# A change to a kernel

A Trainium2 kernel in raw Bass. Each change is traced through the code before it is run; then its result is given, and at the end why.

## The inputs

From the reference program:

~~~python
D_MODEL = 2048
BATCH = 1
SEQ = 256
DEPTH = 2
HEAD_DIM = 128
ATTN_HEADS = 12
ATTN_WIDTH = ATTN_HEADS * HEAD_DIM
DILATION_PATTERNS = ((128, 1), (512, 4), (2048, 16))
ATTN_BLOCK = 128
CONV_WIDTH = 1536
CONV_KERNEL = 3
RET_HEADS = 12
RET_HEAD_DIM = 128
RET_WIDTH = RET_HEADS * RET_HEAD_DIM
RET_CHUNK = 128
ROPE_BASE = 10000.0
NORM_EPS = 1e-6
IN_WIDTHS = (ATTN_WIDTH, ATTN_WIDTH, ATTN_WIDTH, ATTN_WIDTH,
             CONV_WIDTH, CONV_WIDTH, CONV_WIDTH, CONV_WIDTH,
             RET_WIDTH, RET_WIDTH, RET_WIDTH, RET_WIDTH,
             D_MODEL, D_MODEL, D_MODEL)
N_IN = sum(IN_WIDTHS)
kernel_name = "hybrid_dilated_conv_retention_gated_merge"
_drawn_inputs = setup_inputs
def setup_inputs(seed: int = 0) -> dict:
    key = jax.random.key(seed)
    ks = jax.random.split(key, 11)
    f32 = jnp.float32
    x = jax.random.normal(ks[0], (BATCH, SEQ, D_MODEL), f32)
    pre_norm_g = 1.0 + 0.1 * jax.random.normal(ks[1], (DEPTH, D_MODEL), f32)
    post_norm_g = 1.0 + 0.1 * jax.random.normal(ks[2], (DEPTH, D_MODEL), f32)
    w_in = jax.random.normal(ks[3], (DEPTH, D_MODEL, N_IN), f32) * (D_MODEL ** -0.5)
    conv_w = jax.random.normal(ks[4], (DEPTH, CONV_KERNEL, CONV_WIDTH), f32) * (CONV_KERNEL ** -0.5)
    conv_b = 0.02 * jax.random.normal(ks[5], (DEPTH, CONV_WIDTH), f32)
    w_branch_a = jax.random.normal(ks[6], (DEPTH, ATTN_WIDTH, D_MODEL), f32) * (ATTN_WIDTH ** -0.5)
    w_branch_c = jax.random.normal(ks[7], (DEPTH, CONV_WIDTH, D_MODEL), f32) * (CONV_WIDTH ** -0.5)
    w_branch_r = jax.random.normal(ks[8], (DEPTH, RET_WIDTH, D_MODEL), f32) * (RET_WIDTH ** -0.5)
    w_out = jax.random.normal(ks[9], (DEPTH, D_MODEL, D_MODEL), f32) * (D_MODEL ** -0.5)
    return {"x": x, "pre_norm_g": pre_norm_g, "post_norm_g": post_norm_g, "w_in": w_in,
            "conv_w": conv_w, "conv_b": conv_b, "w_branch_a": w_branch_a,
            "w_branch_c": w_branch_c, "w_branch_r": w_branch_r, "w_out": w_out}
def setup_inputs(seed=0):
    import zlib
    import numpy as np
    out = dict(_drawn_inputs(seed))
    spreads = {}
    factors = {'conv_b': 3.398}
    for name, (base, spread) in spreads.items():
        noise = np.random.default_rng([zlib.crc32(name.encode()), seed]).standard_normal(out[name].shape)
        drawn = base * np.exp(spread * noise) if base else spread * noise
        out[name] = __import__('jax').numpy.asarray(drawn.astype(out[name].dtype))
    for name, factor in factors.items():
        out[name] = (out[name] * factor).astype(out[name].dtype)
    return out
~~~

## The kernel

This version passes the check below. Parts that the changes do not touch are left out, as marked.

~~~python
import math
from contextlib import ExitStack
import numpy as np
import concourse.bass as bass
from concourse import mybir
F32 = mybir.dt.float32
F32R = mybir.dt.float32r
ALU = mybir.AluOpType
ACT = mybir.ActivationFunctionType
AX_X = mybir.AxisListType.X
P = 128
DEPTH = 2
D_MODEL = 2048
SEQ = 256
TILES = SEQ // P
# ... lines 16 to 20 left out
COLS = 512
HPB = COLS // P
GROUPS = WIDTH // COLS
OUT_BLOCKS = D_MODEL // COLS
KT = D_MODEL // P
KT_MIX = WIDTH // P
CHUNK = 4
HALF = 2
RAW_SLOTS = 5
SPLIT_SLOTS = 4
SIDE_BANKS = 4
MIXERS = ("attention", "conv", "retention")
# ... lines 33 to 39 stand in the diff
PLAIN_TAIL = tuple(("gate", j) for j in range(OUT_BLOCKS)) + tuple(("branch", j) for j in range(OUT_BLOCKS))
TAIL = {"attention": PLAIN_TAIL, "conv": PLAIN_TAIL, "retention": PLAIN_TAIL}
PAIRED_GATES = {"attention": (2,), "conv": (2,), "retention": (2,)}
# ... lines 43 to 46 left out
for _name, _n in CONST_PARTS:
    CONST_AT[_name] = (CONST_COLS, CONST_COLS + _n)
    CONST_COLS += _n
PARAM_COLS = KT + 4 * KT_MIX
def layer_blocks():
    blocks = []
    for b, mixer in enumerate(MIXERS):
# ... lines 54 to 57 left out
        for kind, j in TAIL[mixer]:
# ... lines 59 to 65 left out
BLOCKS = layer_blocks()
NBLOCKS = len(BLOCKS)
PER_BLOCK_GROUP = len(ROLES["attention"])
MIXER_BLOCKS = PER_BLOCK_GROUP * GROUPS + 2 * OUT_BLOCKS
BLOCK_NO = {b[3]: n for n, b in enumerate(BLOCKS)}
def gate_block(mixer, j):
# ... lines 72 to 88 stand in the diff
    while n < NBLOCKS:
        if n in PAIRS:
            at = [2 * CHUNK, 2 * CHUNK]
# ... lines 92 to 102 left out
UNITS = layer_units()
HALVES = len(UNITS)
def touches(n, unit):
    kind, m, _at = unit
    return m == n if kind == "half" else n in (m, m + 1)
FIRST_HALF = [min(h for h, u in enumerate(UNITS) if touches(n, u)) for n in range(NBLOCKS)] + [HALVES]
LAST_HALF = [max(h for h, u in enumerate(UNITS) if touches(n, u)) for n in range(NBLOCKS)]
UNIT_AT = {u: h for h, u in enumerate(UNITS)}
FIRST_NORMAL = [min(h for h, u in enumerate(UNITS) if u[:2] == ("half", n)) for n in range(NBLOCKS)]
PAIRED = 2
PAIR_CHUNKS = PAIRED * KT // CHUNK
CROSSED = PAIRED * CHUNK // HALF
# ... lines 115 to 118 left out
    i, part = (h % PAIRED, h // PAIRED) if h < CROSSED else divmod(h, CHUNK // HALF)
# ... lines 120 to 130 left out
CHUNK_LIST = layer_chunks()
# ... lines 132 to 136 left out
    kind, n, at = place(l, h)
# ... lines 138 to 145 left out
    before = sum(s == step for s in PAIR_ORDER[:SUMS[kind][0]])
# ... lines 147 to 169 left out
SLOT_OF = raw_slots()
AHEAD = SPLIT_SLOTS
# ... lines 172 to 182 left out
B = KT // HALF
SQ = 32
QUADS = P // SQ
TURNS = ((0, 3), (3, 6), (6, 9), (9, 12), (12, 14), (14, 16))
STARTS = [0]
for _kind, _n, _at in UNITS:
# ... lines 189 to 225 stand in the diff
MERGE_AT = [LAST_HALF[branch_block("retention", j)] + 1 for j in range(OUT_BLOCKS)]
MERGE_DUE = {MERGE_AT[j] + 2: j for j in range(MERGE_TURNED, OUT_BLOCKS)}
MERGE_DRAIN_DUE = {h + AHEAD: j for h, j in MERGE_DUE.items()}
MERGE_TURN_DUE = {MERGE_AT[j] + i + AHEAD: (j, i) for j in range(MERGE_TURNED) for i in range(len(TURNS))}
# ... lines 230 to 234 left out
    for h, (kind, n, at) in enumerate(UNITS):
        if kind in ("p1", "q5") and at == 0:
            steps.append(("pair", kind, n))
        for what, mixer, g in PE_DUE.get(h, []):
# ... lines 239 to 242 left out
SIDE_LIST = side_list()
SIDE_STEPS = len(SIDE_LIST)
STEP = {key: m for m, key in enumerate(SIDE_LIST)}
READY_STEPS = [sum(key[0] != "pair" for key in SIDE_LIST[:m]) for m in range(SIDE_STEPS + 1)]
FORMS = {"p6": 0, "q3": 1, "p7": 2, "q5": 3}
# ... lines 248 to 252 left out
def build(nc, x, xT, w_in, w_attention, w_conv, w_retention, w_out, post_g, params, consts, out):
    weights = {
        "w_in": w_in.rearrange("l (k p) n -> p (l k) n", p=P),
        "attention": w_attention.rearrange("l (k p) n -> p (l k) n", p=P),
        "conv": w_conv.rearrange("l (k p) n -> p (l k) n", p=P),
        "retention": w_retention.rearrange("l (k p) n -> p (l k) n", p=P),
# ... lines 259 to 264 stand in the diff
        def sb(name, shape, dt=F32):
            return ctx.enter_context(nc.sbuf_tensor(name, shape, dt))
        def sem(name):
            return ctx.enter_context(nc.semaphore(name))
# ... lines 269 to 275 left out
        merged = sb("merged", [P, TILES, D_MODEL])
        gates = sb("gates", [P, TILES, D_MODEL])
        vq_sb = sb("vq_sb", [P, 2, TILES, COLS])
        v_sb, q_sb = vq_sb[:, 0], vq_sb[:, 1]
        post_gain = vq_sb[:, :, :, :].rearrange("p a t c -> p (a t c)")
        k_sb = sb("k_sb", [P, TILES, COLS])
        z_sb = sb("z_sb", [P, TILES, COLS])
        qT = sb("qT", [P, HPB, SEQ])
        kT = sb("kT", [P, HPB, SEQ])
        probs = sb("probs", [P, HPB, 3 * P])
        probsT = sb("probsT", [P, HPB, 3 * P])
        prodT = probsT[:, :, 0:2 + SEQ]
        sh_lead = sb("sh_lead", [P, len(FORMS), CHUNK, P], F32R)
        sh_trail = sb("sh_trail", [P, len(FORMS), CHUNK, P], F32R)
# ... lines 290 to 294 left out
        def const(name):
            a, b = CONST_AT[name]
            return cst[:, a:b]
        ident = const("ident")
        gamma_q = const("gamma_q").rearrange("p (h t) -> p h t", t=TILES)
        gamma_v = const("gamma_v").rearrange("p (h t) -> p h t", t=TILES)
        rope = {n: const(n).rearrange("p (t f) -> p t f", t=TILES) for n in ("cos", "sin", "neg_sin")}
        xT_sb = merged[:, :, :].rearrange("p t c -> p (t c)").rearrange("p (k s) -> p k s", s=SEQ)
        forms = merged[:, 0, :].rearrange("p (f k s) -> p f k s", f=len(FORMS), k=CHUNK)
# ... lines 304 to 310 left out
        x_ssq, x_sum, x_rstd, x_sq = stat[:, 56:64], stat[:, 0:2], stat[:, 2:4], stat[:, 4:6]
        y_sum, y_rstd = stat[:, 12:14], stat[:, 14:16]
        y_ssq = [stat[:, 64 + 8 * t:64 + 8 * t + OUT_BLOCKS + 1] for t in range(TILES)]
        neg_max, row_sum, row_inv = stat[:, 16:24], stat[:, 24:32], stat[:, 32:40]
# ... lines 315 to 320 stand in the diff
        trail_ready = sem("trail_ready")
        half_done = sem("half_done")
        evicted = [sem(f"evicted{i}") for i in range(2)]
        side_ready = sem("side_ready")
        drained = [sem(f"drained{i}") for i in range(SIDE_BANKS)]
# ... lines 326 to 334 left out
        tables_in = sem("tables_in")
        residual_in = [sem(f"residual_in{j}") for j in range(OUT_BLOCKS)]
        zeroed = sem("zeroed")
        post_gain_in = sem("post_gain_in")
# ... lines 339 to 344 left out
        x_rstd_ready = sem("x_rstd_ready")
        x_lead = sem("x_lead")
        sig_ready = sem("sig_ready")
        rotated = sem("rotated")
        maxes = sem("maxes")
        neg_max_ready = sem("neg_max_ready")
        exp_ready = sem("exp_ready")
        inv_ready = sem("inv_ready")
        conv_steps = sem("conv_steps")
        conv_gated = sem("conv_gated")
# ... lines 355 to 362 stand in the diff
        probs_turned = sem("probs_turned")
# ... lines 364 to 371 left out
        merged_ready = sem("merged_ready")
        merged_turned = sem("merged_turned")
        merged_trail = sem("merged_trail")
        y_squared = sem("y_squared")
        y_sum_ready = sem("y_sum_ready")
        y_rstd_ready = sem("y_rstd_ready")
        residual_out = sem("residual_out")
        output_out = sem("output_out")
        summed = sem("summed")
        form_summed = sem("form_summed")
        form_lead = sem("form_lead")
        form_trail = sem("form_trail")
        pair_copied = sem("pair_copied")
        pair_rest = sem("pair_rest")
# ... lines 386 to 395 left out
        def done_block(l, n):
            if l == 0 and n < PAIRED:
                return done_half(l, max(h for h in range(FIRST_HALF[PAIRED]) if place(l, h)[1] == n))
            return done_half(l, LAST_HALF[n])
        def done_product(l, kind, n):
            return done_half(l, UNIT_AT[kind, n, CHUNK // HALF - 1])
        def moved_out(l, n):
            return evicted[n % 2], l * (TILES * NBLOCKS // 2) + TILES * (n // 2 + 2)
# ... lines 404 to 407 left out
        def bank_no(l, m):
            return step_no(l, m) % SIDE_BANKS
        def step_ready(l, m):
            return side_ready, l * READY_STEPS[SIDE_STEPS] + READY_STEPS[m] - X_STEPS + 1
        def step_drained(l, m):
            return drained[bank_no(l, m)], step_no(l, m) // SIDE_BANKS + 2
# ... lines 414 to 424 left out
        group_no = {(m, g): GROUPS * i + g for i, m in enumerate(MIXERS) for g in range(GROUPS)}
        sig_tiles = count(sig_ready, TILES * 3 * GROUPS)
        rotated_tiles = count(rotated, 2 * TILES * GROUPS)
        lead_steps = count(out_lead, TILES * 3 * GROUPS + TILES * OUT_BLOCKS)
# ... lines 429 to 435 stand in the diff
                return z_turned, l * 3 * GROUPS + group_no[mixer, g] + 1
# ... lines 437 to 442 stand in the diff
        def pair_no(l, n):
# ... lines 444 to 454 stand in the diff
            return STEP["merge", j, t]
# ... lines 456 to 459 left out
        def bank(n, t):
            return ps[2 * (n % 2) + t]
        def side(l, m):
            return ps[4 + bank_no(l, m)]
# ... lines 464 to 473 left out
        def quads(tile, t):
            return by_quad(tile)[:, :, t]
        def head_quads(tile, t, h):
            return by_quad(tile)[:, :, t, h]
        def cut(ap):
            return ap.rearrange("p (h j a) -> p j h a", h=HPB, j=QUADS)
        def cut_head(ap):
            return ap.rearrange("p (j a) -> p j a", j=QUADS)
        def heads4(ap):
            return ap.rearrange("p (h c) -> p h c", h=HPB)
# ... lines 484 to 577 left out
        def _(pe):
            def transposes(l, m, sources):
                pe.wait_ge(*side_bank_free(l, m))
                for i, s in enumerate(sources):
# ... lines 582 to 588 stand in the diff
                    for h in range(HPB):
                        s = STEP["scores", mixer, g, h]
# ... lines 591 to 595 left out
                        else:
                            pe.matmul(side(l, s)[:, 0:SEQ], kT[:, h, 0:P], qT[:, h, :], start=True, stop=True)
# ... lines 598 to 604 stand in the diff
                    else:
                        for i in range(HPB):
                            pe.wait_ge(*step_drained(l, STEP["scores", mixer, g, i]))
# ... lines 608 to 747 left out
        def _(act):
# ... lines 749 to 767 left out
            def evict(l, n):
                kind, mixer, role, j = BLOCKS[n][3]
                if n == 0:
                    act.wait_ge(x_rstd_ready, l + 1)
# ... lines 772 to 778 stand in the diff
                            act.wait_ge(*step_ready(l, STEP["values", "attention", before, HPB // 2 - 1]))
                        for t in range(TILES):
# ... lines 781 to 792 left out
                elif kind == "gate" and n in PAIR_OF:
                    act.wait_ge(*moved_out(l, n))
                    for t in range(TILES):
                        cols = slice(COLS * j, COLS * (j + 1))
                        act.activation(gates[:, t, cols], gates[:, t, cols], ACT.Sigmoid,
                                       scale=x_rstd[:, t:t + 1]).then_inc(gate_ready, 1)
# ... lines 799 to 804 stand in the diff
                        act.activation(gates[:, t, COLS * j:COLS * (j + 1)], bank(n, t)[:, :],
                                       ACT.Sigmoid, scale=x_rstd[:, t:t + 1]).then_inc(evicted[n % 2], 1)
# ... lines 807 to 809 left out
                        square_y(l, n, t)
            def pair_copy(l, what, n):
# ... lines 812 to 818 stand in the diff
                elif what == "p1" and MIXERS.index(mixer) == 1:
                    for before in range(j, j + 2):
                        act.wait_ge(*moved_out(l, branch_block(MIXERS[0], before)))
# ... lines 822 to 835 left out
            def square_y(l, n, t):
                j = BLOCKS[n][3][3]
                act.activation(z_sb[:, t, :], bank(n, t)[:, :], ACT.Square, scale=D_MODEL ** -0.5,
                               accum_out=y_ssq[t][:, j:j + 1]).then_inc(y_squared, 1)
            def lead_of_step(l, s, dst):
# ... lines 841 to 847 stand in the diff
                        act.wait_ge(*step_drained(l, STEP["values", mixer, g, i]))
                elif what == "z" and mixer == "conv":
                    act.wait_ge(conv_gated, l * (TILES * GROUPS) + TILES * (g + 1))
                elif what == "z":
                    act.wait_ge(ret_gated, l * GROUPS + (g + 1))
                elif mixer == "retention":
# ... lines 854 to 865 stand in the diff
                for j in range(QUADS):
                    act.dma_start(tile[SQ * j:SQ * (j + 1), :].rearrange("b (i c) -> b i c", i=QUADS),
                                  rows[j]).then_inc(back[to], 16)
            def side_work(l, what, mixer, g):
                if what.endswith("_away"):
# ... lines 871 to 882 stand in the diff
                    s0 = STEP["values", mixer, g, 0]
                    for i in range(HPB // 2):
                        act.wait_ge(*step_drained(l, s0 + i))
                    act.activation(q_sb[:, :, :].rearrange("p a c -> p (a c)"),
                                   ret_o.rearrange("p h t e -> p (h t e)"), ACT.Square).then_inc(o_squared, 1)
                elif what == "out":
                    if mixer != "conv":
                        act.wait_ge(*turned(l, "z", mixer, g))
                    for t in range(TILES):
                        dst = oT_lead[:, HPB * g:HPB * (g + 1), tok(t)]
                        if mixer == "conv":
                            act.wait_ge(conv_product, l * (TILES * GROUPS) + TILES * g + t + 1)
                        act.activation(dst, out_source(mixer, t), ACT.Copy).then_inc(out_lead, 1)
# ... lines 896 to 994 left out
        def _(dve):
# ... lines 996 to 1056 left out
            def rotate(l, n, g, role):
                dst = q_sb if role == "q" else k_sb
                dve.wait_ge(*done_block(l, n))
                for t in range(TILES):
                    src = bank(n, t)[:, :].rearrange("p (h s f) -> p h s f", h=HPB, s=2)
                    sin_part = work2[:, 1, :].rearrange("p (h s f) -> p h s f", h=HPB, s=2)
                    if t > 0:
                        dve.wait_ge(*rotated_tiles(l, TILES * (2 * g + "qk".index(role)) + t))
                    for s in range(2):
                        table = rope["neg_sin" if s == 0 else "sin"][:, t, :]
                        dve.scalar_tensor_tensor(sin_part[:, :, s, :], src[:, :, 1 - s, :], x_rstd[:, t:t + 1],
                                                 table.unsqueeze(1).to_broadcast((P, HPB, 64)),
                                                 ALU.mult, ALU.mult)
                    cos = rope["cos"][:, t, :].unsqueeze(1).to_broadcast((P, 2 * HPB, 64))
                    dve.scalar_tensor_tensor(
                        work2[:, 0, :].rearrange("p (h f) -> p h f", f=64),
                        bank(n, t)[:, :].rearrange("p (h f) -> p h f", f=64), x_rstd[:, t:t + 1], cos,
                        ALU.mult, ALU.mult).then_inc(evicted[n % 2], 1)
                    dve.wait_ge(evicted[n % 2], l * (TILES * NBLOCKS // 2) + (TILES * (n // 2 + 1) + t + 1))
                    dve.tensor_tensor(quads(dst, t), cut(work2[:, 0, :]), cut(work2[:, 1, :]),
                                      ALU.add).then_inc(rotated, 1)
# ... lines 1078 to 1136 left out
            def gain_y(l, n, t):
                j = BLOCKS[n][3][3]
                cols = slice(COLS * j, COLS * (j + 1))
                dve.tensor_tensor(merged[:, t, cols], bank(n, t)[:, :], post_gain[:, cols],
                                  ALU.mult).then_inc(evicted[n % 2], 1)
            def mean_y(l, t):
                dve.wait_ge(y_squared, l * (TILES * OUT_BLOCKS) + TILES * (OUT_BLOCKS - 1) + t + 1)
                dve.tensor_reduce(y_sum[:, t:t + 1], y_ssq[t], AX_X, ALU.add).then_inc(y_sum_ready, 1)
            def trail_of_step(l, s, lead_count, lead, dst):
                dve.wait_ge(*lead_steps(l, lead_count))
# ... lines 1147 to 1174 stand in the diff
                    dve.wait_ge(inv_ready, 2 * (l * GROUPS + g) + 1)
                    dve.tensor_tensor(row_inv.rearrange("p (h t) -> p h t", t=TILES),
                                      row_inv.rearrange("p (h t) -> p h t", t=TILES),
                                      x_rstd.unsqueeze(1).to_broadcast((P, HPB, TILES)), ALU.mult).then_inc(inv_ready, 1)
# ... lines 1179 to 1185 stand in the diff
                            for t in range(TILES):
                                h = 2 * i + hh
                                last = dve.scalar_tensor_tensor(
# ... lines 1189 to 1201 left out
                elif what == "norm":
                    dve.wait_ge(o_squared, l * GROUPS + (g + 1))
                    dve.tensor_reduce(o_ssq, q_sb[:, :, :].rearrange("p a (b e) -> p (a b) e", e=P), AX_X,
# ... lines 1205 to 1211 stand in the diff
                                head_quads(z_sb, t, h), cut_head(ret_o[:, h, t, :]),
                                o_rstd[:, TILES * h + t:TILES * h + t + 1], head_quads(z_sb, t, h),
# ... lines 1214 to 1221 stand in the diff
                elif what in ("conv0", "conv1", "conv2"):
# ... lines 1223 to 1252 left out
            def turn_back(l, what, mixer, g):
                src = {"q": q_sb, "k": k_sb, "prod": q_sb, "z": z_sb}[what]
                if what == "prod":
                    dst, done = prodT[:, :, 2:], prod_turned
                else:
                    dst, done = {"q": (qT, q_turned), "k": (kT, k_turned), "z": (zT(mixer), z_turned)}[what]
                if what == "prod" and g == 0:
                    dve.memset(prodT[:, :, 0:2], 0.0)
                before = l * 3 * GROUPS + group_no[mixer, 0 if what == "q" else g]
                if before > 0:
                    dve.wait_ge(out_trail, TILES * before)
                to = "q" if what == "prod" else what
                dve.wait_ge(back[to], 16 * QUADS * trips(l, to, mixer, g))
                squares = src.rearrange("p t c -> p (t c)").rearrange("p (i t h a) -> p t h i a", i=QUADS, t=TILES, h=HPB)
# ... lines 1267 to 1286 stand in the diff
                for i in range(HPB):
                    k = HPB * j + i
                    last = dve.scalar_tensor_tensor(hT_trail[:, k, tok(t)], side(l, m)[:, head(i)],
# ... lines 1290 to 1404 left out
    log_count = np.where(held > 0, np.log(np.maximum(held, 1.0)), -1e30)
    causal = (tk >= tq).astype(np.float64)
# ... lines 1407 to 1414 left out
    by_tile = lambda a: a.reshape(TILES, P, -1).transpose(1, 0, 2).reshape(P, -1)
    parts["cos"], parts["sin"] = by_tile(np.cos(angle)), by_tile(np.sin(angle))
# ... lines 1417 to 1445 left out
~~~

## The check

Each version is built for the chip and then run in the instruction-level simulator with its race detector on. The run must end, and the outputs must be finite and agree with the reference within bounds. A version can fail by a data race, a semaphore race, a deadlock, NaN or inf, wrong values, a read of memory that it has not written, or a refusal by the build. The simulator fills memory that was never written with NaN and refuses most reads of bytes that still belong to an earlier tile. The race detector takes semaphore waits and drains, with what follows from them, as order. Queue order serves between TensorE's matmuls and transposes, except in the row-tile case below; on another engine it does not order a compute instruction's write after an earlier compute instruction's read, whatever the distance. It also counts as data races, when nothing orders them, two engines on one PSUM bank and 32-partition quadrant, reads included; two matmuls from different row tiles of one tiling mode into one bank and quadrant; and two Pool instructions in which different Q7 cores both read or both write the same 16 partitions, the cores being counted from each operand's start partition. A wait on an engine's compute instruction covers its earlier compute instructions. Most reads of SBUF or PSUM bytes last written under another tensor's name are refused, padding included.

## Change 1, to the kernel above

~~~diff
--- before.py
+++ after.py
@@ -33,7 +33,7 @@
 SECTION = {"attention": {"q": 0, "k": 1, "v": 2, "z": 3},
            "conv": {"u": 4, "b": 5, "c": 6, "z": 7},
            "retention": {"q": 8, "k": 9, "v": 10, "z": 11}}
-ROLES = {"attention": "vqkz", "conv": "zbuc", "retention": "vqkz"}
+ROLES = {"attention": "qkzv", "conv": "zbuc", "retention": "vqkz"}
 GATES_AT = 12 * GROUPS
 X_STEPS = TILES * KT // HPB
 MERGE_TURNED = 2
@@ -72,17 +72,20 @@
     return BLOCK_NO["gate", mixer, "", j]
 def branch_block(mixer, j):
     return BLOCK_NO["branch", mixer, "", j]
+def role_block(mixer, role, g):
+    return BLOCK_NO["mix", mixer, role, g]
 def first_block(mixer, g):
     return MIXER_BLOCKS * MIXERS.index(mixer) + PER_BLOCK_GROUP * g
 PAIRS = sorted([gate_block(m, j) for m in MIXERS for j in PAIRED_GATES[m]]
-               + [first_block("conv", g) + 2 for g in range(GROUPS)])
+               + [first_block("conv", g) + 2 for g in range(GROUPS)]
+               + [first_block("attention", g) for g in range(1, GROUPS)])
 GATE_PAIRS = [n for n in PAIRS if BLOCKS[n][3][0] == "gate"]
 PAIR_OF = {n + i: n for n in PAIRS for i in range(2)}
 PRODUCTS = {"p1": ((0, 0), None), "q5": ((0, 0), (1, 0)), "p6": ((0, 0), (1, 1)), "p7": ((1, 0), (1, 1)),
             "q3": ((1, 1), None), "p2": ((0, 1), None), "q4": ((0, 0), (0, 1))}
 PAIR_ORDER = ("p1", 0, "q3", 0, "q5", 0, "p2", 0, "p6", 1, "p7", 1, "q4", 1, 1)
 PAIR_CHUNK_ORDER = ((0, 0), (0, 2), (1, 0), (1, 1), (0, 3), (0, 1), (1, 2), (1, 3))
-SUMS = {"q5": (1, "p1"), "p7": (3, None), "p6": (5, "q5"), "q4": (9, "p6")}
+SUMS = {"q5": (1, "p1"), "p7": (3, None), "p6": (5, "q5"), "q4": (10, "p6")}
 P2_LAST = PAIR_ORDER.index("p2") > max(i for i, step in enumerate(PAIR_ORDER) if step == 0)
 def layer_units():
     units, n = [], 0
@@ -189,37 +192,35 @@
     STARTS.append(STARTS[-1] + (1 if _kind in PRODUCTS else TILES))
 def unit_after(n, at):
     return next(h for h in range(HALVES) if STARTS[h] >= STARTS[FIRST_HALF[n]] + TILES * at)
+COUNTED_FROM = {"attention": 2, "conv": 0, "retention": 0}
 def due(table, offset=0):
     out = {}
     for mixer, whats in table.items():
         for g in range(GROUPS):
             for what, at in whats:
-                out.setdefault(unit_after(first_block(mixer, g), at) + offset, []).append((what, mixer, g))
+                h = unit_after(first_block(mixer, g) + COUNTED_FROM[mixer], at)
+                out.setdefault(h + offset, []).append((what, mixer, g))
     return out
-def pieces(what, at):
-    return [(what + str(i), at + i) for i in range(len(TURNS))]
 PE_DUE = due({
-    "attention": [("scores", 4 * B), ("values", 5 * B + 3)],
+    "attention": [("scores", 5), ("values", 2 * B + 4.5)],
     "conv": [],
     "retention": [("scores", 3 * B + 7), ("values", 4 * B + 3)]})
 ACT_DUE = due({
-    "attention": [("q_away", 2 * B - 1), ("q_back", 2 * B + 1), ("k_away", 3 * B - 1), ("k_back", 3 * B + 1),
-                  ("exp", 4 * B + 1), ("z_away", 5 * B + 4), ("z_back", 6 * B + 4), ("out", 6 * B + 6.5)],
+    "attention": [("q_scale", -2), ("q_away", -2), ("q_back", 0), ("k_scale", 0), ("k_away", 0), ("k_back", 2),
+                  ("exp0", 6), ("p0_away", 6), ("exp1", 6), ("p1_away", 6), ("p0_back", 8), ("p1_back", 9),
+                  ("z_away", 2 * B + 6), ("z_back", 2 * B + 8), ("out", 2 * B + 11)],
     "conv": [("z_away", 2 * B + 10.5), ("z_back", 2 * B + 13.5), ("prod_away", 2 * B + 15), ("prod_back", 2 * B + 17),
              ("out", 2 * B + 23)],
     "retention": [("q_away", 2 * B + 1), ("q_back", 2 * B + 3), ("k_away", 3 * B + 1), ("k_back", 3 * B + 3),
                   ("square", 4 * B + 3), ("z_away", 4 * B + 6), ("z_back", 4 * B + 8), ("out", 5 * B + 3)]}, AHEAD)
 DVE_DUE = due({
-    "attention": [("q", 2 * B + 4), ("k", 3 * B + 4), ("scores", 4 * B), ("sums", 4 * B + 2)]
-                 + pieces("probs", 4 * B + 3) + [("values", 5 * B + 3), ("z", 6 * B + 6), ("out", 6 * B + 7)],
+    "attention": [("q", 3), ("k", 4), ("scores", 5), ("sums", 7), ("p0", 11), ("p1", 12),
+                  ("values", 2 * B + 4.5), ("z", 2 * B + 10.5), ("out", 2 * B + 12)],
     "conv": [("gate", 2 * B + 10), ("z", 2 * B + 17), ("prod", 2 * B + 20), ("conv0", 2 * B + 20), ("conv1", 2 * B + 21),
              ("conv2", 2 * B + 22), ("product", 2 * B + 23), ("out", 2 * B + 24)],
     "retention": [("q", 2 * B + 6), ("k", 3 * B + 5), ("scores", 3 * B + 7), ("values", 4 * B + 3),
                   ("norm", 4 * B + 4), ("gate", 4 * B + 5), ("z", 5 * B + 2), ("out", 5 * B + 4)]}, AHEAD)
 EVICT_DUE = {LAST_HALF[n] + AHEAD: n for n in range(NBLOCKS - 1)}
-VALUES_LATE = 4
-for _n in [first_block("attention", g) for g in range(1, GROUPS)]:
-    EVICT_DUE[LAST_HALF[_n] + AHEAD + VALUES_LATE] = EVICT_DUE.pop(LAST_HALF[_n] + AHEAD)
 SQUARES_FROM = B + 3
 X_AFTER = {5: (0, 1), 6: (2, 3)}
 EVICT_DUE[SQUARES_FROM + OUT_BLOCKS + 2] = EVICT_DUE.pop(LAST_HALF[0] + AHEAD)
@@ -259,6 +260,8 @@
         "w_out": w_out.rearrange("l (k p) n -> p (l k) n", p=P),
     }
     bounce = {what: nc.dram_tensor(f"bounce_{what}", (P, TILES * COLS), F32).ap() for what in ("q", "k", "z")}
+    for what in ("p0", "p1"):
+        bounce[what] = nc.dram_tensor(f"bounce_{what}", (P, HPB // 2 * 3 * P), F32).ap()
     x_rows = x.rearrange("(t p) d -> p t d", p=P)
     out_rows = out.rearrange("(t p) d -> p t d", p=P)
     with ExitStack() as ctx:
@@ -315,6 +318,7 @@
         o_ssq, o_rstd = stat[:, 40:48], stat[:, 48:56]
         work = probs[:, :, :].rearrange("p h c -> p (h c)")
         work2 = work[:, 0:2 * COLS].rearrange("p (s c) -> p s c", s=2)
+        spare = gates[:, 0, 0:HPB * 3 * P].rearrange("p (s c) -> p s c", s=2)
         ret_o = work[:, 0:HPB * TILES * P].rearrange("p (h t e) -> p h t e", h=HPB, t=TILES)
         raw_in = [sem(f"raw_in{i}") for i in range(RAW_SLOTS)]
         lead_ready = sem("lead_ready")
@@ -355,8 +359,10 @@
         out_trail = sem("out_trail")
         conv_product = sem("conv_product")
         conv_joined = sem("conv_joined")
-        away = {what: sem(what + "_away") for what in ("q", "k", "z")}
-        back = {what: sem(what + "_back") for what in ("q", "k", "z")}
+        away = {what: sem(what + "_away") for what in ("q", "k", "z", "p0", "p1")}
+        back = {what: sem(what + "_back") for what in ("q", "k", "z", "p0", "p1")}
+        q_scaled = sem("q_scaled")
+        k_scaled = sem("k_scaled")
         q_turned = sem("q_turned")
         k_turned = sem("k_turned")
         prod_turned = sem("prod_turned")
@@ -429,7 +435,7 @@
         merged_tiles = count(merged_ready, 2 * TILES * OUT_BLOCKS)
         def turned(l, what, mixer, g):
             if what == "probs":
-                return probs_turned, len(TURNS) * (l * GROUPS + g + 1)
+                return probs_turned, 2 * (l * GROUPS + g + 1)
             if what == "prod":
                 return prod_turned, l * GROUPS + g + 1
             if what == "z":
@@ -437,6 +443,8 @@
             i = GROUPS * (mixer == "retention") + g
             return {"q": q_turned, "k": k_turned}[what], l * 2 * GROUPS + i + 1
         def trips(l, what, mixer, g):
+            if what in ("p0", "p1"):
+                return l * GROUPS + g + 1
             if what == "k":
                 return l * 2 * GROUPS + GROUPS * (mixer == "retention") + g + 1
             return l * 3 * GROUPS + group_no[mixer, g] + 1
@@ -444,11 +452,13 @@
             return l * len(PAIRS) + PAIRS.index(n)
         def gate_sigmoids(l, n):
             return gate_ready, TILES * (2 * (l * len(GATE_PAIRS) + GATE_PAIRS.index(PAIR_OF[n])) + n - PAIR_OF[n] + 1)
+        def scaled(l, role, g):
+            return {"q": q_scaled, "k": k_scaled}[role], TILES * (l * (GROUPS - 1) + g)
         def pair_tile(n, i, t):
-            kind, _mixer, _role, j = BLOCKS[n][3]
+            kind, mixer, _role, j = BLOCKS[n][3]
             if kind == "gate":
                 return gates[:, t, COLS * (j + i):COLS * (j + i + 1)]
-            return quads((v_sb, q_sb)[i], t)
+            return quads((v_sb, q_sb)[i] if mixer == "conv" else (q_sb, k_sb)[i], t)
         def in_order(n, ap):
             return ap if BLOCKS[n][3][0] == "gate" else cut(ap)
         def merge_step(j, t):
@@ -582,7 +592,6 @@
                     last = pe.transpose(side(l, m)[:, head(i)], s, ident)
                 last.then_inc(side_ready, 1)
             def side_steps(l, what, mixer, g):
-                n0 = first_block(mixer, g)
                 if what == "scores":
                     pe.wait_ge(*turned(l, "q", mixer, g))
                     pe.wait_ge(*turned(l, "k", mixer, g))
@@ -598,7 +607,7 @@
                             pe.matmul(side(l, s)[:, SEQ:3 * P], kT[:, h, P:SEQ], qT[:, h, P:SEQ],
                                       start=True, stop=True).then_inc(side_ready, 1)
                 elif what == "values":
-                    pe.wait_ge(*moved_out(l, n0))
+                    pe.wait_ge(*moved_out(l, role_block(mixer, "v", g)))
                     s0 = STEP["values", mixer, g, 0]
                     if mixer == "attention":
                         pe.wait_ge(*turned(l, "probs", mixer, g))
@@ -772,7 +781,7 @@
                 if kind == "mix":
                     copy_to = {("attention", "v"): v_sb, ("attention", "q"): q_sb, ("attention", "k"): k_sb,
                                ("conv", "b"): k_sb}.get((mixer, role))
-                    if copy_to is not None:
+                    if copy_to is not None and n not in PAIR_OF:
                         act.wait_ge(*done_block(l, n))
                         before = {("attention", "v"): j - 1}.get((mixer, role), -1)
                         if before >= 0:
@@ -799,6 +808,7 @@
                 elif kind == "gate":
                     act.wait_ge(*done_block(l, n))
                     if mixer == MIXERS[0] and j == 0:
+                        act.wait_ge(*turned(l, "probs", mixer, GROUPS - 1))
                         if l > 0:
                             act.wait_ge(residual_out, l * (16 * OUT_BLOCKS))
                     for t in range(TILES):
@@ -812,7 +822,10 @@
                 kind, mixer, _role, j = BLOCKS[n][3]
                 i, t = {"p1": (0, 0), "p6": (1, 0), "p7": (0, 1)}[what]
                 act.wait_ge(*done_product(l, what, n))
-                if what == "p1" and kind == "mix" and j == 0:
+                if what == "p1" and kind == "mix" and mixer != "conv":
+                    act.wait_ge(*turned(l, "q", mixer, j - 1))
+                    act.wait_ge(*turned(l, "k", mixer, j - 1))
+                elif what == "p1" and kind == "mix" and j == 0:
                     act.wait_ge(*step_ready(l, STEP["values", "attention", GROUPS - 1, HPB // 2 - 1]))
                 elif what == "p1" and kind == "mix":
                     act.wait_ge(*turned(l, "prod", mixer, j - 1))
@@ -841,7 +854,11 @@
                 act.wait_ge(*step_ready(l, s))
                 act.activation(dst, heads4(side(l, s)[:, :]), ACT.Copy).then_inc(out_lead, 1)
             def send_away(l, what, mixer, g):
-                n0 = first_block(mixer, g)
+                if what in ("p0", "p1"):
+                    part = int(what[1])
+                    act.wait_ge(exp_ready, HPB * (l * GROUPS + g) + HPB // 2 * (part + 1))
+                    act.dma_start(bounce[what], spare[:, part]).then_inc(away[what], 16)
+                    return
                 tile = {"q": q_sb, "prod": q_sb, "k": k_sb, "z": z_sb}[what]
                 if what == "z" and mixer == "attention":
                     for i in range(HPB // 2):
@@ -854,12 +871,17 @@
                     act.wait_ge(*rotated_tiles(l, TILES * (2 * g + "qk".index(what) + 1)))
                 elif what == "prod":
                     act.wait_ge(conv_joined, l * (TILES * GROUPS) + TILES * (g + 1))
+                elif role_block(mixer, what, g) in PAIR_OF:
+                    act.wait_ge(*scaled(l, what, g))
                 else:
-                    act.wait_ge(*moved_out(l, n0 + 1 + (what == "k")))
+                    act.wait_ge(*moved_out(l, role_block(mixer, what, g)))
                 to = "q" if what == "prod" else what
                 act.dma_start(bounce[to], tile.rearrange("p t c -> p (t c)")).then_inc(away[to], 16)
             def bring_back(l, what, mixer, g):
-                tile = {"q": q_sb, "prod": q_sb, "k": k_sb, "z": z_sb}[what].rearrange("p t c -> p (t c)")
+                if what in ("p0", "p1"):
+                    tile = spare[:, int(what[1])]
+                else:
+                    tile = {"q": q_sb, "prod": q_sb, "k": k_sb, "z": z_sb}[what].rearrange("p t c -> p (t c)")
                 to = "q" if what == "prod" else what
                 act.wait_ge(away[to], 16 * trips(l, to, mixer, g))
                 rows = bounce[to].rearrange("(i b) (j c) -> j b i c", i=QUADS, j=QUADS)
@@ -871,12 +893,26 @@
                     send_away(l, what[:-5], mixer, g)
                 elif what.endswith("_back"):
                     bring_back(l, what[:-5], mixer, g)
-                elif what == "exp":
-                    act.wait_ge(neg_max_ready, l * GROUPS + (g + 1))
-                    for h in range(HPB):
-                        for t, cols in ((0, slice(0, P)), (1, slice(P, 3 * P))):
+                elif what in ("q_scale", "k_scale"):
+                    n = role_block(mixer, what[0], g)
+                    if n in PAIR_OF:
+                        tile, done = {"q": (q_sb, q_scaled), "k": (k_sb, k_scaled)}[what[0]]
+                        act.wait_ge(*moved_out(l, n))
+                        for t in range(TILES):
+                            act.activation(quads(tile, t), quads(tile, t), ACT.Copy,
+                                           scale=x_rstd[:, t:t + 1]).then_inc(done, 1)
+                elif what in ("exp0", "exp1"):
+                    part = int(what[-1])
+                    if l > 0 and g == 0 and part == 0:
+                        act.wait_ge(residual_out, l * (16 * OUT_BLOCKS))
+                    act.wait_ge(neg_max_ready, 2 * (l * GROUPS + g) + part + 1)
+                    by_quarter = spare[:, part].rearrange("p (j h c a) -> p h c j a", j=QUADS, h=HPB // 2, c=3)
+                    for h in range(HPB // 2 * part, HPB // 2 * (part + 1)):
+                        for t, tiles in ((0, slice(0, 1)), (1, slice(1, 3))):
                             c = TILES * h + t
-                            last = act.activation(probs[:, h, cols], probs[:, h, cols], ACT.Exp,
+                            taken = probs[:, h, tiles.start * P:tiles.stop * P]
+                            last = act.activation(by_quarter[:, h % (HPB // 2), tiles],
+                                                  taken.rearrange("p (c j a) -> p c j a", j=QUADS, a=SQ), ACT.Exp,
                                                   bias=neg_max[:, c:c + 1], accum_out=row_sum[:, c:c + 1])
                         last.then_inc(exp_ready, 1)
                 elif what == "square":
@@ -1147,28 +1183,28 @@
                 dve.tensor_tensor(dst, heads4(side(l, s)[:, :]), lead.bitcast(F32),
                                   ALU.subtract).then_inc(drained[bank_no(l, s)], 1)
             def side_work(l, what, mixer, g):
-                n0 = first_block(mixer, g)
-                if what[:-1] == "probs":
-                    turn(l, what[:-1], mixer, g, int(what[-1]))
+                if what in ("p0", "p1"):
+                    turn(l, what, mixer, g)
                 elif what in ("q", "k", "prod", "z"):
                     turn_back(l, what, mixer, g)
                 elif what == "scores":
                     for h in range(HPB):
                         s = STEP["scores", mixer, g, h]
                         dve.wait_ge(*step_ready(l, s))
-                        if mixer == "attention":
-                            dve.scalar_tensor_tensor(probs[:, h, :], side(l, s)[:, 0:3 * P], P ** -0.5,
-                                                     const("log_count"), ALU.mult, ALU.add).then_inc(drained[bank_no(l, s)], 1)
-                        else:
+                        if mixer != "attention":
                             dve.tensor_tensor(probsT[:, h, :], side(l, s)[:, 0:3 * P], const("causal"),
                                               ALU.mult).then_inc(drained[bank_no(l, s)], 1)
-                    if mixer == "attention":
-                        for h in range(HPB):
-                            dve.wait_ge(*step_drained(l, STEP["scores", mixer, g, h]))
-                        by_tile = neg_max.rearrange("p (h t) -> p h t", t=TILES)
-                        dve.tensor_reduce(by_tile[:, :, 0], probs[:, :, 0:P], AX_X, ALU.max, negate=True)
-                        dve.tensor_reduce(by_tile[:, :, 1], probs[:, :, P:3 * P], AX_X, ALU.max,
-                                          negate=True).then_inc(neg_max_ready, 1)
+                            continue
+                        dve.scalar_tensor_tensor(probs[:, h, :], side(l, s)[:, 0:3 * P], P ** -0.5,
+                                                 const("log_count"), ALU.mult, ALU.add).then_inc(drained[bank_no(l, s)], 1)
+                        if h % 2:
+                            two = slice(h - 1, h + 1)
+                            for i in range(h - 1, h + 1):
+                                dve.wait_ge(*step_drained(l, STEP["scores", mixer, g, i]))
+                            by_tile = neg_max.rearrange("p (h t) -> p h t", t=TILES)
+                            dve.tensor_reduce(by_tile[:, two, 0], probs[:, two, 0:P], AX_X, ALU.max, negate=True)
+                            dve.tensor_reduce(by_tile[:, two, 1], probs[:, two, P:3 * P], AX_X, ALU.max,
+                                              negate=True).then_inc(neg_max_ready, 1)
                 elif what == "sums":
                     dve.wait_ge(exp_ready, l * (HPB * GROUPS) + HPB * (g + 1))
                     dve.reciprocal(row_inv, row_sum).then_inc(inv_ready, 1)
@@ -1179,7 +1215,7 @@
                 elif what == "values" and mixer == "attention":
                     s0 = STEP["values", mixer, g, 0]
                     dve.wait_ge(inv_ready, 2 * (l * GROUPS + (g + 1)))
-                    dve.wait_ge(*moved_out(l, n0 + 3))
+                    dve.wait_ge(*moved_out(l, role_block(mixer, "z", g)))
                     for i in range(HPB // 2):
                         dve.wait_ge(*step_ready(l, s0 + i))
                         for hh in range(2):
@@ -1205,7 +1241,7 @@
                                       ALU.add).then_inc(o_ssq_ready, 1)
                 elif what == "gate" and mixer == "retention":
                     dve.wait_ge(o_rstd_ready, l * GROUPS + (g + 1))
-                    dve.wait_ge(*moved_out(l, n0 + 3))
+                    dve.wait_ge(*moved_out(l, role_block(mixer, "z", g)))
                     for h in range(HPB):
                         for t in range(TILES):
                             last = dve.scalar_tensor_tensor(
@@ -1214,8 +1250,8 @@
                                 ALU.mult, ALU.mult)
                     last.then_inc(ret_gated, 1)
                 elif what == "gate":
-                    dve.wait_ge(*moved_out(l, n0))
-                    dve.wait_ge(*moved_out(l, n0 + 1))
+                    dve.wait_ge(*moved_out(l, role_block(mixer, "z", g)))
+                    dve.wait_ge(*moved_out(l, role_block(mixer, "b", g)))
                     for t in range(TILES):
                         dve.tensor_tensor(z_sb[:, t, :], z_sb[:, t, :], k_sb[:, t, :],
                                           ALU.mult).then_inc(conv_gated, 1)
@@ -1267,20 +1303,18 @@
                 for t in range(TILES):
                     last = dve.transpose(dst[:, :, tok(t)].rearrange("p h (i b) -> p h i b", i=QUADS), squares[:, t])
                 last.then_inc(done, 1)
-            def turn(l, what, mixer, g, piece):
-                src, dst, done = probs, probsT, probs_turned
-                if piece == 0:
+            def turn(l, what, mixer, g):
+                part = int(what[1])
+                if part == 0:
                     before = l * 3 * GROUPS + group_no[mixer, g]
                     if before > 0:
                         dve.wait_ge(out_trail, TILES * before)
-                    dve.wait_ge(exp_ready, l * (HPB * GROUPS) + HPB * (g + 1))
-                a, b = TURNS[piece]
-                for n in range(a, b):
-                    i, j = n // QUADS, n % QUADS
-                    rows = src[SQ * i:SQ * (i + 1), :, :].rearrange("p h (c x) -> p h c x", c=3)
-                    turned_to = dst[SQ * j:SQ * (j + 1), :, :].rearrange("p h (c x) -> p h c x", c=3)
-                    last = dve.transpose(turned_to[:, :, :, SQ * i:SQ * (i + 1)], rows[:, :, :, SQ * j:SQ * (j + 1)])
-                last.then_inc(done, 1)
+                dve.wait_ge(back[what], 16 * QUADS * trips(l, what, mixer, g))
+                squares = spare[:, part].rearrange("p (i h c a) -> p h c i a", i=QUADS, h=HPB // 2, c=3)
+                for h in range(HPB // 2):
+                    last = dve.transpose(probsT[:, HPB // 2 * part + h, :].rearrange("p (c i b) -> p c i b", c=3, i=QUADS),
+                                         squares[:, h])
+                last.then_inc(probs_turned, 1)
             def x_trail_of(l, t, j):
                 m = x_no(t, j)
                 dve.wait_ge(x_lead, (l - 1) * X_STEPS + (m + 1))
~~~

### Trace

1. The diff in order.
 - `ROLES["attention"]` becomes "qkzv".
 - `role_block`; `PAIRS` gains `first_block("attention", g)` for g=1,2; `SUMS["q4"]` goes from 9 to 10.
 - `COUNTED_FROM`, new attention due tables, `VALUES_LATE` removed.
 - DRAM `bounce["p0"/"p1"]` [128,768]; `spare` = `gates[:, 0, 0:1536]` in two halves of 768.
 - Semaphores `away`/`back` for p0 and p1, `q_scaled`, `k_scaled`; `turned` for probs is now 2 per group.
 - `trips`, `scaled`, `pair_tile` (q_sb/k_sb for attention).
 - PE: values waits on `role_block(..."v")`.
 - ACT: no copy for paired q/k; gate 0 waits for turned probs; `pair_copy` p1 waits; send/back of p0, p1; scales; exp0/exp1 write `spare`.
 - DVE: maxima two heads at a time; `role_block` waits; `turn` reads `spare`.

2. Blocks. Group 0 is q=0, k=1, z=2, v=3; groups 1 and 2 start at 4 and 8. `BLOCK_NO` is keyed by `b[3]`, unpacked elsewhere as `kind, mixer, role, j`, so `("mix", mixer, role, g)` matches. For conv "zbuc", z and b give n0 and n0+1; retention z gives n0+3. All three replacements are equal to the old numbers.

3. Time base. A normal block has 8 halves of `TILES`=2 starts. A pair has 7 products × 2 units plus 8 normal halves, giving 22 units and 30 starts. With base = z start, `at`=-2 is STARTS base-4. `PAIR_ORDER` ends "q4", 1, 1, so that is unit base-2, and the ACT key is base+2. The last unit touching q is the second q4 unit, base-3, evicted at base+1; k ends at base-1, evicted at base+3. `k_scale` is at base+4. Do the scale steps come before the pair is complete? No: each key is one past its eviction, and the steps also hold `act.wait_ge(*moved_out(l, n))`.

4. Group 0 has no pair: z starts at half 16. The q eviction moved to B+3+4+2 = 17, k is at 15+4=19. q_away falls at 18, k_away at 20. Since `n in PAIR_OF` is false there, `send_away` uses `moved_out`. Both are already issued on ACT, so no wait points forward.

5. `scaled`: TILES*(l*2+g) gives 2, 4 in layer 0 and 6, 8 in layer 1; each `q_scale` adds 2. This agrees. The scale is in place in q_sb/k_sb, after the pair's eviction, and the DMA waits for both increments.

6. p1 overwrites q_sb t=0, p6 k_sb t=0, p7 q_sb t=1. Does the earlier group still use them? `turned(l,"q",...)` and `turned(l,"k",...)` are DVE completions after the back DMAs. That closes ACT's writes. The DVE part of a pair is in left-out lines.

7. Scores. DVE q and k fall at keys 7 and 8 after base, PE scores at PE unit 5. With four split slots, step 8 needs PE half 4, which precedes unit 5. ACT k_back is at key 6. No cycle. DVE scores at 9, ACT exps at 10, DVE sums at 11, backs at 12 and 13, p0 and p1 at 15 and 16. PE values come at 20.5, after the v eviction key 19. The chain goes forward.

8. Counts. Heads 1 and 3 each give one `neg_max_ready`: 2 per group, and exp waits 2*(l*3+g)+part+1, so 1, 2, then 3, 4; the last is 12. `exp_ready` gives 4 per group; p0_away waits +2, p1_away +4. `back` receives 4 DMAs × 16 = 64 per group, and `turn` waits 64*trips. `probs_turned` gives 2 per group, as `turned` says. A wait on the second reduce covers the first.

9. Layout. `by_quarter` splits 768 as j=4, h=2, c=3, a=32. For t=0 the operand is [P,1,4,32], for t=1 [P,2,4,32]; `taken` has the same shape. `rows[j]` is [32,4,192], and 192 = 2·3·32, so partition 32j+b holds query 32i+b, key quarter j. `squares[:, h]` is [P,3,4,32]; DVE block transposes put key 32j+a on the partition and query 32i+b in the column of `probsT`. The Trainium skill gives the DVE transpose as 32×32 blocks, which is what this uses. The result equals the removed quadrant moves.

10. Reuse of `spare`. Does exp0 of g+1 overwrite bytes that DVE `turn` of g still reads? exp0 waits on `neg_max_ready`, raised by DVE after p0 and p1 of g in its queue; a wait covers earlier instructions. The back DMA waits for the full `away` count, and DVE for the full 64. The Trainium skill (DMA page) says only the full increment means the data landed; these are full counts. The bounce rewrite follows by the same chain.

11. `spare` against gates: columns 0–1535 of tile 0 meet gates 0, 1 and half of 2/3's pair (1024–1535). Gate 0's eviction waits for `turned(l,"probs",mixer,GROUPS-1)` = 2*(3l+3). Gate 1 and the pair copy of gate 2 come after it on ACT: the p1 unit is eight halves beyond gate 0's end, against an eviction lag of 4. In layer 1 exp0 of g=0 waits `residual_out`, as gate 0 did. Earlier layer-start readers precede x_rstd and the scores.

12. `probs` and `probsT`. DVE writes probs for g+1 after `sums` of g waited on all four exps. `turn` part 0 waits `out_trail` of group g-1; its out is 28 from base, next base is 31, p0 42. That wait points backward. `row_sum` is rewritten only after `neg_max_ready`, which follows DVE's reciprocal.

13. v_sb and post_gain. In layer 1 block 0 (q) writes q_sb, part of `post_gain`. The eviction still has `if n == 0: act.wait_ge(x_rstd_ready, l + 1)`, which follows layer 0's ending, and v comes later on ACT. For g≥1 v waits `values` of g-1.

14. Side banks. Next pair: p1 at 16, q5 at 20, values on the second q5 unit (20.5). Steps p1, q5, values0, values1 take four different banks; the prior four are scores, drained by key 9. ACT z_away at 22 follows DVE values at 20.5. Nothing needed is later.

15. `SUMS["q4"]`: the sum's place in `PAIR_ORDER` moves from 9, a normal half of block 1, to 10. Position 10 is p7; q4 is at 12, with one half between, so the sum still precedes its use. Its raw-slot consequence and the form schedule for an earlier first pair are in lines left out, and no fault can be read from the printed ones.

16. Forecast: no printed line breaks. The riskiest new access is exp writing `spare` in `gates`, closed by `neg_max_ready` between groups, `residual_out` between layers and the turned-probs wait at gate 0. What remains open is the unseen pair machinery with q4 shifted. A pass is forecast.

Verdict before the run: it passes the check (chance of passing: 73 in 100).

### Result

The version passed the check.

## Why change 1 passed

A near version deadlocked:

~~~text
DeadlockException: Deadlock detected!
simulate(): machine quiescent with 60 timeline(s) still parked — deadlock:
  core 0 I-119: parked on SemWait { wait: SyncWait { sync_type: semaphore, id: 106, ant_name: Some("trail_ready"), wait_mode: sem_ge_imm, wait_value: Some(28), wait_reg: None }, receive_overhead_ns: 0 }
  core 0 I-15129: parked on SemWait { wait: SyncWait { sync_type: semaphore, id: 156, ant_name: Some("neg_max_ready"), wait_mode: sem_ge_imm, wait_value: Some(2), wait_reg: None }, receive_overhead_ns: 8 }
[cut]
~~~

From that version to this one:

~~~diff
--- before.py
+++ after.py
@@ -1207,131 +1207,4 @@
                                               negate=True).then_inc(neg_max_ready, 1)
                 elif what == "sums":
-                    dve.wait_ge(form_summed, 5 * l + 2)
-                    dve.tensor_tensor(f22, f21, f22, ALU.subtract).then_inc(form_summed, 1)
-                    dve.tensor_tensor(f21, f11, f21, ALU.subtract)
-                    dve.wait_ge(form_summed, 5 * l + 3)
-                    dve.tensor_tensor(f11, f22, f11, ALU.subtract).then_inc(form_summed, 1)
-                    dve.wait_ge(form_summed, 5 * l + 4)
-                    dve.tensor_tensor(f12, f12, f11, ALU.add).then_inc(form_summed, 1)
-                elif what == "trail":
-                    for t in range(TILES):
-                        dve.wait_ge(form_lead, TILES * l + t + 1)
-                        dve.tensor_tensor(sh_trail[:, 2 * t:2 * t + 2], forms[:, 2 * t:2 * t + 2],
-                                          sh_lead[:, 2 * t:2 * t + 2].bitcast(F32), ALU.subtract).then_inc(form_trail, 1)
-            def rotate(l, n, g, role):
-                dst = q_sb if role == "q" else k_sb
-                dve.wait_ge(*done_block(l, n))
-                for t in range(TILES):
-                    src = bank(n, t)[:, :].rearrange("p (h s f) -> p h s f", h=HPB, s=2)
-                    sin_part = work2[:, 1, :].rearrange("p (h s f) -> p h s f", h=HPB, s=2)
-                    if t > 0:
-                        dve.wait_ge(*rotated_tiles(l, TILES * (2 * g + "qk".index(role)) + t))
-                    for s in range(2):
-                        table = rope["neg_sin" if s == 0 else "sin"][:, t, :]
-                        dve.scalar_tensor_tensor(sin_part[:, :, s, :], src[:, :, 1 - s, :], x_rstd[:, t:t + 1],
-                                                 table.unsqueeze(1).to_broadcast((P, HPB, 64)),
-                                                 ALU.mult, ALU.mult)
-                    cos = rope["cos"][:, t, :].unsqueeze(1).to_broadcast((P, 2 * HPB, 64))
-                    dve.scalar_tensor_tensor(
-                        work2[:, 0, :].rearrange("p (h f) -> p h f", f=64),
-                        bank(n, t)[:, :].rearrange("p (h f) -> p h f", f=64), x_rstd[:, t:t + 1], cos,
-                        ALU.mult, ALU.mult).then_inc(evicted[n % 2], 1)
-                    dve.wait_ge(evicted[n % 2], l * (TILES * NBLOCKS // 2) + (TILES * (n // 2 + 1) + t + 1))
-                    dve.tensor_tensor(quads(dst, t), cut(work2[:, 0, :]), cut(work2[:, 1, :]),
-                                      ALU.add).then_inc(rotated, 1)
-            def evict(l, n):
-                kind, mixer, role, j = BLOCKS[n][3]
-                if n == 0:
-                    dve.wait_ge(x_rstd_ready, l + 1)
-                    dve.wait_ge(tables_in, 16)
-                if kind == "mix" and role == "z":
-                    for t in range(TILES):
-                        dve.wait_ge(*sig_tiles(l, TILES * group_no[mixer, j] + t + 1))
-                        dve.tensor_tensor(quads(z_sb, t), cut(bank(n, t)[:, :]), quads(z_sb, t),
-                                          ALU.mult).then_inc(evicted[n % 2], 1)
-                elif kind == "mix" and mixer == "retention" and role in "qk":
-                    rotate(l, n, j, role)
-                elif kind == "mix" and mixer == "retention":
-                    dve.wait_ge(*done_block(l, n))
-                    for t in range(TILES):
-                        gv = gamma_v[:, HPB * j:HPB * (j + 1), t].unsqueeze(2).to_broadcast((P, HPB, P))
-                        dve.scalar_tensor_tensor(heads4(v_sb[:, t, :]), heads4(bank(n, t)[:, :]),
-                                                 x_rstd[:, t:t + 1], gv, ALU.mult, ALU.mult).then_inc(evicted[n % 2], 1)
-                elif n in PAIR_OF:
-                    dve.wait_ge(*done_block(l, n))
-                    if n == PAIR_OF[n]:
-                        dve.wait_ge(pair_copied, 2 * pair_no(l, n) + 2)
-                    else:
-                        dve.wait_ge(pair_rest, pair_no(l, n - 1) + 1)
-                    dve.wait_ge(*step_drained(l, STEP["pair", "p1" if n == PAIR_OF[n] else "q5", PAIR_OF[n]]))
-                    for t in range(TILES):
-                        tile = pair_tile(PAIR_OF[n], n - PAIR_OF[n], t)
-                        dve.tensor_tensor(tile, in_order(n, bank(n, t)[:, :]), tile, ALU.add).then_inc(evicted[n % 2], 1)
-                    if role == "c":
-                        dve.wait_ge(*moved_out(l, n - 1))
-                        dve.wait_ge(*moved_out(l, n))
-                        for t in range(TILES):
-                            dve.scalar_tensor_tensor(quads(q_sb, t), quads(v_sb, t), x_sq[:, t:t + 1], quads(q_sb, t),
-                                                     ALU.mult, ALU.mult).then_inc(conv_joined, 1)
-                elif kind == "branch":
-                    b = MIXERS.index(mixer)
-                    cols = slice(COLS * j, COLS * (j + 1))
-                    gate = gate_block(mixer, j)
-                    if gate in PAIR_OF:
-                        dve.wait_ge(*gate_sigmoids(l, gate))
-                    else:
-                        dve.wait_ge(*moved_out(l, gate))
-                    dve.wait_ge(*done_block(l, n))
-                    for t in range(TILES):
-                        dst = merged if b == 0 else gates
-                        dve.tensor_tensor(dst[:, t, cols], bank(n, t)[:, :], gates[:, t, cols],
-                                          ALU.mult).then_inc(evicted[n % 2], 1)
-                    if b > 0:
-                        dve.wait_ge(*moved_out(l, n))
-                        for t in range(TILES):
-                            dve.tensor_tensor(merged[:, t, cols], merged[:, t, cols], gates[:, t, cols],
-                                              ALU.add).then_inc(merged_ready, 1)
-                elif kind == "out":
-                    if j == 0:
-                        dve.wait_ge(*step_ready(l, merge_step(OUT_BLOCKS - 1, TILES - 1)))
-                        dve.wait_ge(post_gain_in, l * 16 + 16)
-                    for t in range(TILES):
-                        dve.wait_ge(y_squared, l * (TILES * OUT_BLOCKS) + (TILES * j + t + 1))
-                        gain_y(l, n, t)
-            def gain_y(l, n, t):
-                j = BLOCKS[n][3][3]
-                cols = slice(COLS * j, COLS * (j + 1))
-                dve.tensor_tensor(merged[:, t, cols], bank(n, t)[:, :], post_gain[:, cols],
-                                  ALU.mult).then_inc(evicted[n % 2], 1)
-            def mean_y(l, t):
-                dve.wait_ge(y_squared, l * (TILES * OUT_BLOCKS) + TILES * (OUT_BLOCKS - 1) + t + 1)
-                dve.tensor_reduce(y_sum[:, t:t + 1], y_ssq[t], AX_X, ALU.add).then_inc(y_sum_ready, 1)
-            def trail_of_step(l, s, lead_count, lead, dst):
-                dve.wait_ge(*lead_steps(l, lead_count))
-                dve.tensor_tensor(dst, heads4(side(l, s)[:, :]), lead.bitcast(F32),
-                                  ALU.subtract).then_inc(drained[bank_no(l, s)], 1)
-            def side_work(l, what, mixer, g):
-                if what in ("p0", "p1"):
-                    turn(l, what, mixer, g)
-                elif what in ("q", "k", "prod", "z"):
-                    turn_back(l, what, mixer, g)
-                elif what == "scores":
-                    for h in range(HPB):
-                        s = STEP["scores", mixer, g, h]
-                        dve.wait_ge(*step_ready(l, s))
-                        if mixer == "attention":
-                            dve.scalar_tensor_tensor(probs[:, h, :], side(l, s)[:, 0:3 * P], P ** -0.5,
-                                                     const("log_count"), ALU.mult, ALU.add).then_inc(drained[bank_no(l, s)], 1)
-                        else:
-                            dve.tensor_tensor(probsT[:, h, :], side(l, s)[:, 0:3 * P], const("causal"),
-                                              ALU.mult).then_inc(drained[bank_no(l, s)], 1)
-                    if mixer == "attention":
-                        for h in range(HPB):
-                            dve.wait_ge(*step_drained(l, STEP["scores", mixer, g, h]))
-                        by_tile = neg_max.rearrange("p (h t) -> p h t", t=TILES)
-                        dve.tensor_reduce(by_tile[:, :, 0], probs[:, :, 0:P], AX_X, ALU.max, negate=True)
-                        dve.tensor_reduce(by_tile[:, :, 1], probs[:, :, P:3 * P], AX_X, ALU.max,
-                                          negate=True).then_inc(neg_max_ready, 1)
-                elif what == "sums":
                     dve.wait_ge(exp_ready, l * (HPB * GROUPS) + HPB * (g + 1))
                     dve.reciprocal(row_inv, row_sum).then_inc(inv_ready, 1)
~~~

The place most easily broken is the count of `neg_max_ready`. ACT now asks for `2 * (l * GROUPS + g) + part + 1`, so layer 0, group 0 needs 1 for exp0 and 2 for exp1. DVE supplies two because the reduce and its `.then_inc(neg_max_ready, 1)` stand inside the head loop under `if h % 2:`, firing at heads 1 and 3; the last wait, 12, meets 2 × 6 increments.

In the near version a stale stretch of DVE code was pasted after `elif what == "sums":`. It defines `side_work` a second time, and by Python's rule the later definition replaces the first. That one still reduces all heads together and increments once per group. The message shows it: a wait for `neg_max_ready` at 2, which is exp1 of group 0 in layer 0.

The only further increment comes from group 1's scores, but DVE's next `split_trail` comes first and waits for `lead_ready`, which ACT raises again only in the `split_lead` behind exp1. ACT and DVE so wait on each other; the DVE entry is in the cut part, so that half is likely. The `trail_ready` >= 28 entry is likely a consequence. The rule is the code's counts: a wait must be reachable from increments that do not depend on it.

On a chip. No chip run of this version is shown, and a pass in the simulator leaves that open.

The trace in hindsight. The forecast was right. Step 8 decided it: "Heads 1 and 3 each give one `neg_max_ready`: 2 per group", against waits 1, 2, then 3, 4, up to 12; exactly this count fails in the near version. The trace ranked `spare` as the riskiest access instead, which steps 10 and 11 also close. The result settles, for the simulator, what rested on left-out lines: DVE's part of a pair (step 6), the layer-start readers (end of step 11), the exact side-step list (step 14), and the raw slots and form schedule with q4 at 10 (step 15).

To carry over. When one wait per group is split into two parts, recount the increments in the definition that is really in force, and check that the second one is not issued behind a wait on the consumer's own result.
